# Two-layer transformer with delta, gated-linear and differential attention and experts

A Trainium2 kernel in Tile, and a series of changes to it. Each change is traced through the code, then its result is given.

`run` makes the modulation vectors with `mod_unit` and `mod_a`, normalises the two halves of `x` with `norm_mod`, and passes the result through the layer's attention branches; the second layer ends in `moe`. Products that need accuracy split each operand into a high and a low F32R part, and `mm3` sums three matmuls into PSUM on TensorE, while ScalarE and VectorE do the splits, activations and residuals. In `experts`, `gather` collects tokens for two experts through one-hot matrices, `up` and `down` stream weights in 11 blocks per expert, and `back` scatters the sum into `x`. SBUF tiles share tags: 14 slots of `c`, 8 of `s`, 4 of `d` and one per `con` name, while PSUM has 3 slots of `mm` and 5 of `q`. Tile derives all semaphores from the tile accesses, and a new tile of a full tag waits until an earlier tile's last accessor is done.

## The inputs

The reference program's inputs, by name, type and shape:

~~~text
x: float32 [1, 256, 1024]
c: float32 [1, 1024]
ctx: float32 [1, 256, 1024]
c_ctx: float32 [1024]
w_mod: float32 [2, 1024, 6144]
b_mod: float32 [2, 6144]
norm1_g: float32 [2, 1024]
norm2_g: float32 [2, 1024]
w_in: float32 [2, 1024, 8240]
conv_a: float32 [2, 3, 1536]
a_log: float32 [2, 2, 4]
dt_bias: float32 [2, 2, 4]
gn_a: float32 [2, 128]
w_gate2: float32 [2, 2, 16, 256]
b_gate: float32 [2, 2, 256]
gn_b: float32 [2, 128]
lam_c: float32 [2, 4, 64]
gn_c: float32 [2, 128]
w_o_a: float32 [2, 512, 1024]
w_o_b: float32 [2, 512, 1024]
w_o_c: float32 [2, 512, 1024]
w_out: float32 [2, 1024, 1024]
ffn_w1: float32 [1, 1024, 2816]
ffn_w3: float32 [1, 1024, 2816]
ffn_w2: float32 [1, 2816, 1024]
router_w: float32 [1, 1024, 8]
moe_w1: float32 [1, 8, 1024, 2816]
moe_w3: float32 [1, 8, 1024, 2816]
moe_w2: float32 [1, 8, 2816, 1024]
final_g: float32 [1024]
~~~

## The kernel

This version passes the check below. Parts that the changes do not touch are left out, as marked.

~~~python
import math
from contextlib import ExitStack
import numpy as np
import concourse.bass as bass
import concourse.tile as tile
from concourse import mybir
F32 = mybir.dt.float32
F32R = mybir.dt.float32r
U8 = mybir.dt.uint8
I32 = mybir.dt.int32
AF = mybir.ActivationFunctionType
OP = mybir.AluOpType
AX = mybir.AxisListType
DM = 1024
NT = 512
EPS = 1e-6
LEVELS = (64, 32, 16, 8, 4, 2, 1)
N_CH, N_SM, N_SD = 14, 8, 4
MOE_RAW = (1, 0, 0, 1, 0, 0)
MOE_PART = (1, 1, 1, 0)
def _fm(a, k):
    return a.reshape(k, 128, a.shape[-1]).transpose(1, 0, 2)
def _rows(v):
    return np.broadcast_to(v.reshape(1, -1), (128, v.size))
PAR = {}
def _par_cols():
    o = 0
    sizes = [("cc", 16), ("fin", 8), ("rout", 64)]
    for l in range(2):
        sizes += [(f"bmod{l}", 48), (f"n1{l}", 8), (f"n2{l}", 8), (f"conv{l}", 36), (f"gna{l}", 1),
                  (f"gnb{l}", 1), (f"gnc{l}", 1), (f"alog{l}", 8), (f"dtb{l}", 8), (f"lam{l}", 4)]
    for n, s in sizes:
        PAR[n] = (o, o + s)
        o += s
    return o
PAR_W = _par_cols()
CST = {}
# ... lines 38 to 41 left out
CST_W = max(v[1] for v in CST.values())
def _constants():
# ... lines 44 to 46 left out
    def put(n, v):
        a, b = CST[n]
        c[:v.shape[0], a:b] = v
    put("ident", (t == x).astype(np.float32))
    put("tri0", (t <= x).astype(np.float32))
# ... lines 52 to 57 left out
    for m in range(128):
        if m % 32 < 16:
            perm[m + 16, m] = -1.0
        else:
            perm[m - 16, m] = 1.0
    put("perm", perm)
# ... lines 64 to 68 left out
    for p in range(128):
        ang[p] = (row if p % 64 < 32 else col) * inv[p % 16]
    put("cos", np.cos(ang))
    put("sin", np.sin(ang))
# ... lines 73 to 91 left out
UNITS = ([(0, i) for i in range(2)] + [(512, i) for i in range(2)] + [(1024, i) for i in range(2)]
# ... lines 93 to 95 left out
U_QA, U_KA, U_VA, U_ZA, U_QB, U_KB, U_RB, U_QC, U_KC, U_VB, U_VC, U_G = 0, 2, 4, 6, 8, 9, 10, 12, 14, 16, 18, 20
# ... lines 97 to 102 left out
    def put(n, v):
        p, q = PAR[n]
        par[:, p:q] = v.reshape(128, q - p)
# ... lines 106 to 156 left out
class Prog:
    def __init__(self, tc, I, out, es, dbg=None, stop=None):
        self.tc, self.nc, self.I, self.out, self.dbg, self.stop = tc, tc.nc, I, out, dbg, stop
        self.cp = es.enter_context(tc.tile_pool(name="cst", bufs=1))
        self.st = es.enter_context(tc.tile_pool(name="stream", bufs=1))
        self.wk = es.enter_context(tc.tile_pool(name="work", bufs=1))
        self.pp = es.enter_context(tc.tile_pool(name="psum", bufs=1, space=bass.MemoryType.PSUM))
    def ch(self, shape, name, dt=F32):
        return self.wk.tile([128] + shape, dt, name=name, tag="c", bufs=N_CH)
    def sm(self, shape, name, dt=F32):
        return self.wk.tile([128] + shape, dt, name=name, tag="s", bufs=N_SM)
    def sd(self, shape, name, dt=F32):
        return self.wk.tile([128] + shape, dt, name=name, tag="d", bufs=N_SD)
    def ti(self, shape, name, dt=F32):
        return self.wk.tile([128] + shape, dt, name=name, tag="t", bufs=9)
    def pm(self, shape=(512,), name="pm"):
        return self.pp.tile([128] + list(shape), F32, name=name, tag="mm", bufs=3)
    def pq(self, shape=(512,), name="pq"):
        return self.pp.tile([128] + list(shape), F32, name=name, tag="q", bufs=5)
    def con(self, shape, name, dt=F32):
        return self.cp.tile(shape, dt, name=name, bufs=1)
    def dump(self, name, ap):
        if self.dbg is not None and name in self.dbg:
            self.nc.sync.dma_start(self.dbg[name], ap)
    def load(self, src, shape, tag="raw"):
        n = shape[0]
        if tag == "raw":
            r = self.st.tile([128] + shape, F32, name="raw", tag="raw", bufs=2)
        else:
            r = self.ch(shape, "rawc")
        self.nc.sync.dma_start(r, src.rearrange("p (a b) -> p a b", a=n))
        return r
    def part(self, v):
        nc = self.nc
        h = self.st.tile(list(v.shape), F32R, name="whi", tag="hi", bufs=3)
        l = self.st.tile(list(v.shape), F32R, name="wlo", tag="lo", bufs=3)
        nc.scalar.copy(h, v)
        nc.vector.tensor_sub(l, v, h.bitcast(F32))
        return h, l
    def split(self, hi, lo, src, n_src=None):
        self.nc.scalar.copy(hi, src)
        self.nc.vector.tensor_sub(lo, src, hi.bitcast(F32))
    def mm3(self, p, wh, wl, ah, al, first, last):
        mm = self.nc.tensor.matmul
        mm(p, wh, ah, start=first, stop=False)
        mm(p, wh, al, start=False, stop=False)
        mm(p, wl, ah, start=False, stop=last)
    def setup(self):
        nc, I = self.nc, self.I
        par = self.con([128, PAR_W], "par")
        nc.sync.dma_start(par[:, :PAR["bmod1"][0]], I["par"][:, :PAR["bmod1"][0]])
        self.P = lambda n: par[:, PAR[n][0]:PAR[n][1]]
        cst = self.con([128, CST_W], "cstt")
        nc.sync.dma_start(cst, I["cst"])
        self.C = lambda n: cst[:, CST[n][0]:CST[n][1]]
        self.par = par
        ones = self.con([128, 128], "ones")
        nc.vector.memset(ones, 1.0)
        self.ones = ones
        cb = self.con([128, 4], "cb")
        for k, v in enumerate((EPS, math.log(128 ** -0.5), 1.0, 0.0)):
            nc.vector.memset(cb[:, k:k + 1], v)
        self.eps, self.lnq, self.one, self.zero = (cb[:, k:k + 1] for k in range(4))
        cs = self.con([128, 8, 2], "cs")
        nc.scalar.activation(cs, self.P("cc").rearrange("p (k c) -> p k c", c=2), AF.Silu)
        self.cs = cs
        self.exp_tables()
        self.mod = [self.con([128, 48, 2], f"mod{l}") for l in range(2)]
        self.A = {}
    def setup2(self):
        nc, I = self.nc, self.I
        nc.sync.dma_start(self.par[:, PAR["bmod1"][0]:], I["par"][:, PAR["bmod1"][0]:])
        mk = self.con([128, 900], "mk", U8)
        r = self.st.tile([128, 900], F32, name="raw", tag="raw", bufs=2)
        nc.sync.dma_start(r, I["mk"])
        nc.vector.tensor_copy(mk, r)
        self.mask = mk[:, :896].rearrange("p (d l i) -> p d l i", d=2, l=7)
        self.dmask = mk[:, 896:897]
        wl = self.con([128, 2, 1152], "wlr", F32R)
        for d in range(2):
            r = self.st.tile([128, 1152], F32, name="raw", tag="raw", bufs=2)
            nc.sync.dma_start(r, I["wl"][:, d])
            nc.scalar.copy(wl[:, d], r)
        self.wl = wl
        w2 = self.con([32, 1024], "w2t")
        nc.sync.dma_start(w2, I["w2g"])
        self.w2 = w2
        self.nlam = []
        for l in range(2):
            lam = self.P(f"lam{l}").rearrange("p (a b) -> p a b", a=2)
            t = self.ti([2], "lamt")
            nc.vector.tensor_mul(t, lam[:, :, 0], lam[:, :, 1])
            q = self.pq((2,))
            nc.tensor.matmul(q, self.ones, t, start=True, stop=True)
            s = self.ti([2], "lams")
            nc.scalar.activation(s, q, AF.Exp)
            nl = self.con([128, 1], f"nlam{l}")
            li = 0.8 - 0.6 * math.exp(-0.3 * l)
            nc.vector.tensor_sub(nl, s[:, 1:2], s[:, 0:1])
            nc.vector.tensor_scalar(nl, nl, -li, None, op0=OP.add)
            self.nlam.append(nl)
            g = self.con([128, 1], f"gnc{l}")
            nc.vector.tensor_scalar(g, self.P(f"gnc{l}"), 1.0 - li, None, op0=OP.mult)
            self.A["gnc", l] = g
    def mod_unit(self, l, u):
        nc = self.nc
        w = self.load(self.I["wmod"][l, u], [8, 256])
        p = self.pm()
        for k in range(8):
            nc.tensor.matmul(p[:2, :256], self.cs[:, k], w[:, k], start=k == 0, stop=k == 7)
        r = self.wk.tile([128, 256], F32, name="modr", tag="mr", bufs=2)
        nc.scalar.copy(r[:2], p[:2, :256])
        q = self.pm()
        for a in range(2):
            nc.tensor.transpose(q[:, 2 * a:2 * a + 2], r[:2, a * 128:(a + 1) * 128], self.C("ident")[:2, :2])
        b = self.P(f"bmod{l}")[:, 2 * u:2 * u + 2]
        nc.vector.tensor_add(self.mod[l][:, 2 * u:2 * u + 2, :], q[:, :4].rearrange("p (a b) -> p a b", a=2),
                             b[:, :, None].to_broadcast([128, 2, 2]))
    def mod_a(self, l, i):
        nc = self.nc
        a = self.con([128, 8, 2], f"A{l}{i}")
        s = (1 if i == 1 else 4) * 8
        nc.vector.scalar_tensor_tensor(a, self.mod[l][:, s:s + 8], 1.0,
                                       self.P(f"n{i}{l}")[:, :, None].to_broadcast([128, 8, 2]),
                                       op0=OP.add, op1=OP.mult)
        self.A[l, i] = a
    def exp_tables(self):
        self.tc.keep_in_program_order(self.nc.scalar.preload_act_table_set("natural_log_exp_and_others"))
    def sigmoid(self, dst, x):
        nc = self.nc
        nc.scalar.activation(dst, x, AF.Exp, scale=-1.0)
        nc.scalar.activation(dst, dst, AF.Ln, bias=self.one)
        nc.scalar.activation(dst, dst, AF.Exp, scale=-1.0)
    def rstd(self, ps, n, scale, bias=None):
        nc = self.nc
        t = self.sd([512], "rs")
        nc.scalar.activation(t[:, :n], ps, AF.Ln, bias=self.eps, scale=scale)
        nc.scalar.activation(t[:, :n], t[:, :n], AF.Exp, bias=self.zero if bias is None else bias, scale=-0.5)
        return t
    def norm_stats(self, x):
        nc = self.nc
        p = self.pq()
        for k in range(0, 8, 2):
            sq = self.sd([2, 256], "sq")
            nc.scalar.activation(sq, x[:, k:k + 2], AF.Square)
            for a in range(2):
                nc.tensor.matmul(p[:, :256], self.ones, sq[:, a], start=k + a == 0, stop=k + a == 7)
        return self.rstd(p[:, :256], 256, 1.0 / DM)
    def norm_mod(self, l, i, x, c0):
        nc = self.nc
        A = self.A[l, i]
        s = 0 if i == 1 else 24
        B = self.mod[l][:, s:s + 8]
        n = 512 - c0
        per = 2048 // n
        HH, HL = [], []
        for H, nm in ((HH, "hh"), (HL, "hl")):
            for j in range(8 // per):
                t = self.ch([per, n], nm, F32R)
                H += [t[:, k] for k in range(per)]
        for (a, b, m) in ((0, 256, 1), (256, 512, 0)):
            if a < c0:
                continue
            xs = x[a // 256]
            rs = self.norm_stats(xs)
            v = slice(a - c0, b - c0)
            for k in range(8):
                t = self.sm([512], "nt")
                nc.vector.tensor_mul(t[:, :256], xs[:, k], rs[:, :256])
                nc.scalar.activation(HH[k][:, v], t[:, :256], AF.Identity, bias=B[:, k, m:m + 1],
                                     scale=A[:, k, m:m + 1])
                nc.vector.tensor_scalar(t[:, :256], t[:, :256], A[:, k, m:m + 1], B[:, k, m:m + 1],
                                        op0=OP.mult, op1=OP.add)
                nc.vector.tensor_sub(HL[k][:, v], t[:, :256], HH[k][:, v].bitcast(F32))
        return HH, HL
    def proj(self, l, u, H, c0=0, c1=512):
        hh, hl = H
        w = self.load(self.I["win"][l, u], [8, 256])
        for c in range(2):
            wh, wl = self.part(w[:, :, c * 128:(c + 1) * 128])
            p = self.pm()
            for k in range(8):
                self.mm3(p[:, :c1 - c0], wh[:, k], wl[:, k], hh[k][:, c0:c1], hl[k][:, c0:c1], k == 0, k == 7)
            yield p[:, :c1 - c0]
    def proj_tok(self, l, u, H, dst):
        nc = self.nc
        hh, hl = H
        for c in range(2):
            w = self.load(self.I["win"][l, u + c], [8, 256])
            ws = [self.part(w[:, 4 * j:4 * j + 4]) for j in range(2)]
            for t in range(4):
                p = self.pm()
                s = slice(t * 128, (t + 1) * 128)
                for k in range(8):
                    wh, wl = ws[k // 4]
                    self.mm3(p[:, :256], hh[k][:, s], hl[k][:, s], wh[:, k % 4], wl[:, k % 4], k == 0, k == 7)
                nc.scalar.copy(dst[:, t, c * 256:(c + 1) * 256], p[:, :256])
    def a_proj(self, l, H):
        nc = self.nc
        conv = self.P(f"conv{l}").rearrange("p (c k) -> p c k", k=3)
        T = {}
        for n, u0, c0 in (("k", U_KA, 0), ("v", U_VA, 0), ("q", U_QA, 256 * l)):
            nt = 512 - c0
            T[n] = self.ch([4, nt], n + "T")
            ct = {"q": 0, "k": 4, "v": 8}[n]
            for u in range(2):
                for c, p in enumerate(self.proj(l, u0 + u, H, c0)):
# ... lines 364 to 376 left out
                    if n != "v":
                        sq = self.sd([512], "sq")
                        nc.scalar.activation(sq[:, :nt], d, AF.Square)
                        ps = self.pq()
                        nc.tensor.matmul(ps[:, :nt], self.ones, sq[:, :nt], start=True, stop=True)
                        rs = self.rstd(ps[:, :nt], nt, 1.0, self.lnq if n == "q" else None)
                        nc.vector.tensor_mul(d, d, rs[:, :nt])
        self.T = T
    def small_proj(self, l, H):
        nc = self.nc
        hh, hl = H
        wh, wl = self.part(self.load(self.I["wsm"][l], [8, 48]))
        p = self.pm()
        for k in range(8):
# ... lines 391 to 397 left out
        X = self.sm([4, 16], "X")
# ... lines 399 to 411 left out
        D = {n: self.con([128, 2, 4, 4], n) for n in ("beta", "gc", "negc", "bk", "egl")}
# ... lines 413 to 426 left out
    def a_rows(self, d, tt):
        R = self.pq((4, 128), "R")
        for h in range(4):
            self.nc.tensor.transpose(R[:, h], self.D["gc"][:, d, tt, h:h + 1].to_broadcast([128, 128]),
                                     self.C("ident"))
        return R
    def a_prep(self, l):
# ... lines 434 to 448 left out
        for tt in range(4):
# ... lines 450 to 456 left out
            G = self.pq((4, 128), "G")
            for h in range(4):
                nc.tensor.matmul(G[:, h], T["k"][:, h, cs], T["k"][:, h, cs], start=True, stop=True)
            if out:
                QK = self.pq((4, 128), "QK")
                for h in range(4):
                    nc.tensor.matmul(QK[:, h], T["k"][:, h, cs], T["q"][:, h, qs], start=True, stop=True)
            for d in range(2):
                R = self.a_rows(d, tt)
                E = self.sm([4, 128], "E")
# ... lines 467 to 476 left out
    def a_inv(self, s):
        nc = self.nc
        U = s["U"]
# ... lines 480 to 515 left out
        Q = W1.rearrange("p a i j -> p (a i j)").rearrange("p (d m j) -> p d m j", d=2, m=16)
# ... lines 517 to 526 left out
        for size in (32, 64):
            nm = 512 // size
            for m0 in range(0, 16, nm):
                for d in range(2):
# ... lines 531 to 534 left out
                    V = self.sm([nm, size], "V")
                    rng = []
                    for pr in range(64 // size):
                        r0 = pr * 2 * size
                        lo, hi = slice(r0, r0 + size), slice(r0 + size, r0 + 2 * size)
                        J, K = (lo, hi) if d == 0 else (hi, lo)
# ... lines 541 to 555 left out
    def a_scan(self, l, s):
# ... lines 557 to 561 left out
        S = [None, None]
        wT = {}
        order = [[0, 1, 2, 3], [1, 0, 3, 2]]
        def wt(i, d):
            tt = order[d][i]
            X = self.sm([4, 128], "Xs")
            nc.vector.tensor_mul(X, s["U"][d][:, 4 * tt:4 * tt + 4], bc("negc", d, tt))
            p = self.pq((4, 128), "w")
            for h in range(4):
                mm(p[:, h], s["k"][:, tt, h], X[:, h], start=True, stop=True)
            wT[d] = self.sm([4, 128], "wT")
            nc.scalar.copy(wT[d], p)
        for i in range(4):
            for d in range(2):
# ... lines 576 to 580 left out
                V = self.pq((4, 128), "V")
# ... lines 582 to 591 left out
                if out:
                    vn = self.sm([4, 128], "vn")
                    nc.vector.tensor_mul(vn, V, bc("beta", d, tt))
                    if i:
                        R = self.a_rows(d, tt)
# ... lines 597 to 618 left out
    def head_out(self, l, oT, gn, H, u, name):
# ... lines 620 to 622 left out
        if l == 0:
            yh = self.ch([4, 512], "yh", F32R)
            yl = self.ch([4, 512], "yl", F32R)
        else:
            y = self.ch([2, 4, 256], "yhl", F32R)
            yh, yl = y[:, 0], y[:, 1]
        for h in range(4):
            o = oT[:, h]
            if u is not None and h % 2 == 0:
                pz = self.proj(l, u + h // 2, H, c0)
            sq = self.sd([512], "sq")
            nc.scalar.activation(sq[:, :n], o, AF.Square)
            ps = self.pm()
            nc.tensor.matmul(ps[:, :n], self.ones, sq[:, :n], start=True, stop=True)
            if u is None:
                rs = self.rstd(ps[:, :n], n, 1.0 / 128)
                nc.vector.scalar_tensor_tensor(o, o, gn, rs[:, :n], op0=OP.mult, op1=OP.mult)
            else:
                pv = next(pz)
                z = self.sd([512], "z")
                nc.scalar.activation(z[:, :n], pv, AF.Exp, scale=-1.0)
                nc.vector.scalar_tensor_tensor(o, o, gn, pv, op0=OP.mult, op1=OP.mult)
# ... lines 645 to 648 left out
                nc.vector.tensor_mul(o, o, z[:, :n])
            self.split(yh[:, h], yl[:, h], o)
        if self.dbg is not None and f"{name}{l}" in self.dbg:
            nc.sync.dma_start(self.dbg[f"{name}{l}"][:, :, c0:512], oT)
        return yh, yl
    def delta(self, l, H):
        self.small_proj(l, H)
        self.a_proj(l, H)
        s = self.a_prep(l)
        self.a_inv(s)
        return self.a_scan(l, s)
    def gla_proj(self, l, H):
        nc = self.nc
        q0 = 256 * l
        qk = self.ch([2, 2, 512], "qkB")
        for n, u, c0, sc in ((0, U_QB, q0, 0.125), (1, U_KB, 0, 1.0)):
            for c, p in enumerate(self.proj(l, u, H, c0)):
                nc.scalar.activation(qk[:, n, c, c0:512], p, AF.Copy, scale=sc)
        vB = self.ch([4, 512], "vB")
        self.proj_tok(l, U_VB, H, vB)
        return qk, vB
    def gla(self, l, H, qkv):
        nc = self.nc
        mm = nc.tensor.matmul
        qk, vB = qkv
        oT = self.ch([4, 512 - 256 * l], "oTb")
        S = [None, None]
        G = {}
        bg = self.con([128, 512], "bg")
        nc.sync.dma_start(bg, self.I["bg"][l])
        def logdecay(tt):
            p = self.pq()
            nc.tensor.matmul(p, self.glr[0:32, tt * 128:(tt + 1) * 128], self.w2[:, l * 512:(l + 1) * 512],
                             start=True, stop=True)
            x = self.sm([512], "gx")
            nc.vector.tensor_add(x, p, bg)
            e = self.sm([512], "ge")
            nc.scalar.activation(e, x, AF.Abs)
            nc.scalar.activation(e, e, AF.Exp, scale=-1.0)
            nc.scalar.activation(e, e, AF.Ln, bias=self.one)
            nc.vector.scalar_tensor_tensor(x, x, 0.0, e, op0=OP.min, op1=OP.subtract)
            self.split(gg[:, tt % 2, 0], gg[:, tt % 2, 1], x)
            G[tt] = gg[:, tt % 2]
        for g in range(2):
            out = l == 0 or g == 1
            gg = self.ch([2, 2, 512], "gg", F32R)
            logdecay(2 * g)
            logdecay(2 * g + 1)
            for i in range(2):
                first = g == 0 and i == 0
                last = g == 1 and i == 1
                for d in range(2):
                    t = i if d == 0 else 1 - i
                    tt = 2 * g + t
                    cs = slice(tt * 128, (tt + 1) * 128)
                    Sn = None if last else self.sm([2, 128], "Sb")
                    q = [qk[:, 0, hp, cs] for hp in range(2)]
                    k = [qk[:, 1, hp, cs] for hp in range(2)]
                    rows = [slice(0, 64), slice(64, 128)]
                    egl = [None, None]
                    kq = self.sm([4, 128], "kq")
                    kt, qe = [kq[:, 0], kq[:, 1]], [kq[:, 2], kq[:, 3]]
                    if out:
                        AT = self.sm([2, 2, 128], "ATb")
                        AT = [AT[:, 0], AT[:, 1]]
                        for a, r in enumerate(rows):
                            if d:
                                nc.gpsimd.memset(AT[a], 0.0)
                                continue
                            p = self.pq((2, 128), "dg")
                            for hp in range(2):
                                mm(p[:, hp], k[hp][r], q[hp][r], start=True, stop=True)
                            nc.vector.scalar_tensor_tensor(AT[a], p, 2.0,
                                                           self.C("ident")[:, None].to_broadcast([128, 2, 128]),
                                                           op0=OP.mult, op1=OP.mult)
                    for j, (c0, c1) in enumerate(((0, 3), (3, 6), (6, 9)) if out else ((0, 2),)):
                        FK, FQ = [None, None], [None, None]
                        for hp in range(2):
                            gs = slice(d * 256 + hp * 128, d * 256 + (hp + 1) * 128)
                            f = self.pq((3, 128), "F")
                            w = self.wl[:, d, c0 * 128:c1 * 128]
                            fv = f[:, :c1 - c0]
                            mm(fv, G[tt][:, 0, gs], w, start=True, stop=False)
                            mm(fv, G[tt][:, 1, gs], w, start=False, stop=True)
                            F = self.sm([3, 128], "Fe")
                            nc.scalar.activation(F[:, :c1 - c0], fv, AF.Exp, scale=1.0 / 16)
                            if j == 0:
                                if not last:
                                    kg = self.sm([128], "kg")
                                    nc.vector.tensor_mul(kg, k[hp], F[:, 1])
                                    tp = self.pq((128,), "tp")
                                    nc.tensor.transpose(tp, kg, self.C("ident"))
                                    nc.scalar.copy(kt[hp], tp)
                                    egl[hp] = self.ti([1], "eglb")
                                    nc.gpsimd.tensor_copy(egl[hp], F[:, 0, 127:128] if d == 0 else F[:, 0, 0:1])
                                if out and not first:
                                    nc.vector.tensor_mul(qe[hp], q[hp], F[:, 0])
# ... lines 746 to 792 left out
    def diff_proj(self, l, H):
# ... lines 794 to 796 left out
        T = []
# ... lines 798 to 817 left out
    def diff(self, l, H, qkv):
# ... lines 819 to 822 left out
        for qt in range(2 * l, 4):
# ... lines 824 to 826 left out
            for h in range(4):
# ... lines 828 to 845 left out
                PT = self.sm([4, 128], "PT")
# ... lines 847 to 851 left out
    def residual(self, x, k, p, c0, gate):
        nc = self.nc
        for a, b, m in ((0, 256, 1), (256, 512, 0)):
            if a < c0:
                continue
            xv = x[a // 256][:, k]
            nc.vector.scalar_tensor_tensor(xv, p[:, a - c0:b - c0], gate[:, k, m:m + 1], xv, op0=OP.mult, op1=OP.add)
# ... lines 859 to 881 left out
    def wide(self, l, name, dt=F32):
        n = 512 - 256 * l
        per = 2048 // n
        ts = [self.ch([per, n], name, dt) for _ in range(8 // per)]
        return [ts[k // per][:, k % per] for k in range(8)]
# ... lines 887 to 927 left out
    def route(self, H):
# ... lines 929 to 938 left out
        lt = self.sm([256], "lt")
        nc.scalar.copy(lt[:8], p[:8, :256])
        q = self.pq((2, 8))
        for t in range(2):
            nc.tensor.transpose(q[:, t], lt[:8, t * 128:(t + 1) * 128], self.C("ident")[:8, :8])
        R = {n: self.con([128, 2, 8], n) for n in ("lg", "oh1", "oh2", "sel", "gate", "pos")}
        lg = R["lg"]
        nc.vector.tensor_copy(lg, q)
        self.dump("lg", lg)
        mx = self.ti([2, 2], "mx")
        b8 = lambda a: a[:, :, None].to_broadcast([128, 2, 8])
        e8 = self.C("e8")[:, None].to_broadcast([128, 2, 8])
        for j, oh in enumerate((R["oh1"], R["oh2"])):
            m = mx[:, j]
            nc.vector.tensor_reduce(m, lg, axis=AX.X, op=OP.max)
            nc.vector.tensor_tensor(oh, lg, b8(m), op=OP.is_equal)
            nc.vector.tensor_mul(oh, oh, e8)
            mi = self.ti([2], "mi")
            nc.vector.tensor_reduce(mi, oh, axis=AX.X, op=OP.max)
            nc.vector.tensor_tensor(oh, oh, b8(mi), op=OP.is_equal)
            if j == 0:
                nc.vector.scalar_tensor_tensor(lg, oh, -3.0e38, lg, op0=OP.mult, op1=OP.add)
        w = self.ti([3, 2], "w")
        nc.vector.tensor_sub(w[:, 0], mx[:, 1], mx[:, 0])
# ... lines 963 to 977 left out
        nc.vector.tensor_sub(R["pos"], q[:, 0:2], sel)
        R["most"] = self.con([128, 1], "most")
        nc.vector.tensor_reduce(R["most"], q[:, 2], axis=AX.X, op=OP.max)
        self.R = R
        ht = []
        for n, h in enumerate((hh, hl)):
            t_ = self.ch([2, 1024], "ht", F32R)
            for t in range(2):
                for j in range(2):
                    p = self.pq((4, 128))
                    for k in range(4):
                        nc.tensor.transpose(p[:, k], h[4 * j + k][:, t * 128:(t + 1) * 128].bitcast(F32),
                                            self.C("ident"))
                    nc.scalar.copy(t_[:, t, j * 512:(j + 1) * 512], p.rearrange("p a b -> p (a b)"))
            ht.append(t_)
        self.ht = ht
    def raw_tag(self):
        self.n_raw = (self.n_raw + 1) % len(MOE_RAW)
        return "raw" if MOE_RAW[self.n_raw] else "c"
    def part_moe(self, v):
        self.n_part = (self.n_part + 1) % len(MOE_PART)
        if MOE_PART[self.n_part]:
            return self.part(v)
        nc = self.nc
        t = self.ch([2] + list(v.shape[1:]), "wp", F32R)
        h, l = t[:, 0], t[:, 1]
        nc.scalar.copy(h, v)
        nc.vector.tensor_sub(l, v, h.bitcast(F32))
        return h, l
    def experts(self, base, x):
        nc, R = self.nc, self.R
        mm = nc.tensor.matmul
        pos = R["pos"]
        if base:
            pos = self.ti([2, 8], "pos2")
            nc.vector.tensor_scalar(pos, R["pos"], -float(base), None, op0=OP.add)
        def gather(e):
            oh = self.sm([2, 2, 128], "oh", F32R)
            for t in range(2):
                for a in range(2):
                    nc.vector.tensor_scalar(oh[:, t, a], self.C("iota"), pos[:, t, e + a:e + a + 1],
                                            R["sel"][:, t, e + a:e + a + 1], op0=OP.is_equal, op1=OP.mult)
            ohT = self.sm([2, 256], "ohT", F32R)
            p = self.pm((2, 256))
            for a in range(2):
                for t in range(2):
                    nc.tensor.transpose(p[:, a, t * 128:(t + 1) * 128], oh[:, t, a].bitcast(F32), self.C("ident"))
            nc.scalar.copy(ohT, p)
            q = self.pm((2,))
            for a in range(2):
                for t in range(2):
                    mm(q[:, a:a + 1], oh[:, t, a].bitcast(F32), R["gate"][:, t, e + a:e + a + 1],
                       start=t == 0, stop=t == 1)
            gs = self.ti([2], "gs")
            nc.vector.tensor_copy(gs, q)
            hg = [self.ch([8, 256], "hg", F32R) for n in range(2)]
            G[e // 2] = hg, ohT, gs
            for k in range(0, 8, 2):
                for n in range(2):
                    p = self.pm((2, 256))
                    for a in range(2):
                        f = (k + a) * 128
                        for t in range(2):
                            mm(p[:, a], self.ht[n][:, t, f:f + 128], oh[:, t].rearrange("p a b -> p (a b)"),
                               start=t == 0, stop=t == 1)
                    nc.scalar.copy(hg[n][:, k:k + 2], p)
                yield
        def up(e, fb):
            hg = G[e // 2][0]
            es = slice((e % 2) * 128, (e % 2 + 1) * 128)
            p = self.pm()
            for j in range(2):
                w = self.load(self.I["m13"][e, fb, j], [4, 512], self.raw_tag())
                for k in range(4):
                    if k % 2 == 0:
                        wh, wl = self.part_moe(w[:, k:k + 2])
                    kk = 4 * j + k
                    self.mm3(p, hg[0][:, kk, es], hg[1][:, kk, es], wh[:, k % 2], wl[:, k % 2], kk == 0, kk == 7)
            s = self.sm([256], "ms")
            nc.scalar.activation(s, p[:, :256], AF.Silu)
            nc.vector.tensor_mul(s, s, p[:, 256:])
            return s
        def down(e, fb, s):
            if fb == 0:
                Y[e] = [self.pq((512,), "y") for _ in range(2)]
            tp = self.pq((2, 128), "tp")
            for a in range(2):
                nc.tensor.transpose(tp[:, a], s[:, a * 128:(a + 1) * 128], self.C("ident"))
            m = self.sm([2, 2, 128], "mt", F32R)
            nc.scalar.copy(m[:, 0], tp)
            nc.vector.tensor_sub(m[:, 1], tp, m[:, 0].bitcast(F32))
            w = self.load(self.I["m2"][e, fb], [2, 1024], self.raw_tag())
            for a in range(2):
                wh, wl = self.part_moe(w[:, a])
                for b in range(2):
                    bs = slice(b * 512, (b + 1) * 512)
                    self.mm3(Y[e][b], m[:, 0, a], m[:, 1, a], wh[:, bs], wl[:, bs],
                             fb == 0 and a == 0, fb == 10 and a == 1)
        def back(e):
            ohT, gs = G[e // 2][1:]
            for b in range(2):
                f = self.sm([512], "yf")
                nc.vector.tensor_scalar(f, Y[e][b], gs[:, e % 2:e % 2 + 1], None, op0=OP.mult)
                yh, yl = self.sm([512], "yh", F32R), self.sm([512], "yl", F32R)
                self.split(yh, yl, f)
                for c in range(2):
                    p = self.pm((2, 256))
                    for a in range(2):
                        fs = slice((2 * c + a) * 128, (2 * c + a + 1) * 128)
                        mm(p[:, a], yh[:, fs], ohT[:, e % 2], start=True, stop=False)
                        mm(p[:, a], yl[:, fs], ohT[:, e % 2], start=False, stop=True)
                    for a in range(2):
                        k = 4 * b + 2 * c + a
                        nc.vector.scalar_tensor_tensor(x[:, k], p[:, a], self.mod[1][:, 40 + k, 0:1], x[:, k],
                                                       op0=OP.mult, op1=OP.add)
        G, Y = {}, {}
# ... lines 1094 to 1096 left out
        for e in range(8):
            for fb in range(11):
# ... lines 1099 to 1106 left out
                if nxt:
                    next(nxt, None)
            if e == 6 and not base:
                R["cnt"] = self.con([128, 1], "cnt", I32)
                self.tc.keep_in_program_order(nc.vector.tensor_copy(R["cnt"], R["most"]))
        down(*prev)
        back(7)
    def moe(self, x, H):
        nc, tc = self.nc, self.tc
        self.route(H)
        self.n_raw = self.n_part = 0
        self.experts(0, x)
        with tc.If(nc.values_load(self.R["cnt"][0:1, 0:1], min_val=0, max_val=256) > 128):
            self.experts(128, x)
    def load_x(self):
        x = [self.ch([8, 256], f"x{j}") for j in range(2)]
        for j in range(2):
            self.nc.sync.dma_start(x[j], self.I["x"][j])
        return x
    def run(self):
# ... lines 1127 to 1129 left out
        for u in range(8):
            self.mod_unit(0, u)
        self.mod_a(0, 1)
        self.setup2()
        for l in range(2):
            H = self.norm_mod(l, 1, x, 0)
# ... lines 1136 to 1138 left out
            for u in range(8, 24):
                self.mod_unit(l, u)
            self.mod_a(l, 2)
            if l == 0:
                for u in range(8):
# ... lines 1144 to 1169 left out
            if l == 0:
                H = self.norm_mod(l, 2, x, 0)
# ... lines 1172 to 1177 left out
            else:
                H = self.norm_mod(l, 2, x, 256)
# ... lines 1180 to 1188 left out
def program(tc, I, out, dbg=None, stop=None):
    with ExitStack() as es:
        Prog(tc, I, out, es, dbg, stop).run()
def kernel(**inputs):
# ... lines 1193 to 1197 left out
    for name, a in packed.items():
        a = np.ascontiguousarray(a)
        arrays[f"in_{name}_dram"] = a
        args[name] = nc.dram_tensor(f"in_{name}_dram", a.shape, mybir.dt.from_np(a.dtype), kind="ExternalInput").ap()
    out = nc.dram_tensor("out_0_dram", (128, 8, 256), F32, kind="ExternalOutput").ap()
# ... lines 1203 to 1208 left out
~~~

## The check

Each version is built for the chip and then run in the instruction-level simulator with its race detector on. The run must end, and the outputs must be finite and agree with the reference within bounds. A version can fail by a data race (a PSUM bank conflict among them), a semaphore race, a deadlock, NaN or inf, wrong values, a read of memory that it has not written, or a refusal by the build. The simulator fills memory that was never written with NaN and refuses most reads of bytes that still belong to an earlier tile. Tile gives a tile its slot at its first write; tiles of one tag take their slots in the order in which the code first writes them, while other ready work may be reordered; a deadlock over slots is found when the kernel is built.

## Change 1, to the kernel above

~~~diff
--- before.py
+++ after.py
@@ -264,7 +264,7 @@
         p = self.pm()
         for k in range(8):
             nc.tensor.matmul(p[:2, :256], self.cs[:, k], w[:, k], start=k == 0, stop=k == 7)
-        r = self.wk.tile([128, 256], F32, name="modr", tag="mr", bufs=2)
+        r = self.sd([256], "modr")
         nc.scalar.copy(r[:2], p[:2, :256])
         q = self.pm()
         for a in range(2):
@@ -676,9 +676,11 @@
         G = {}
         bg = self.con([128, 512], "bg")
         nc.sync.dma_start(bg, self.I["bg"][l])
+        w2 = self.con([32, 512], "w2t")
+        nc.sync.dma_start(w2, self.I["w2g"][:, l * 512:(l + 1) * 512])
         def logdecay(tt):
             p = self.pq()
-            nc.tensor.matmul(p, self.glr[0:32, tt * 128:(tt + 1) * 128], self.w2[:, l * 512:(l + 1) * 512],
+            nc.tensor.matmul(p, self.glr[0:32, tt * 128:(tt + 1) * 128], w2,
                              start=True, stop=True)
             x = self.sm([512], "gx")
             nc.vector.tensor_add(x, p, bg)
@@ -1063,7 +1065,7 @@
             tp = self.pq((2, 128), "tp")
             for a in range(2):
                 nc.tensor.transpose(tp[:, a], s[:, a * 128:(a + 1) * 128], self.C("ident"))
-            m = self.sm([2, 2, 128], "mt", F32R)
+            m = self.sd([2, 2, 128], "mt", F32R)
             nc.scalar.copy(m[:, 0], tp)
             nc.vector.tensor_sub(m[:, 1], tp, m[:, 0].bitcast(F32))
             w = self.load(self.I["m2"][e, fb], [2, 1024], self.raw_tag())
@@ -1076,9 +1078,9 @@
         def back(e):
             ohT, gs = G[e // 2][1:]
             for b in range(2):
-                f = self.sm([512], "yf")
+                f = self.sd([512], "yf")
                 nc.vector.tensor_scalar(f, Y[e][b], gs[:, e % 2:e % 2 + 1], None, op0=OP.mult)
-                yh, yl = self.sm([512], "yh", F32R), self.sm([512], "yl", F32R)
+                yh, yl = self.sd([512], "yh", F32R), self.sd([512], "yl", F32R)
                 self.split(yh, yl, f)
                 for c in range(2):
                     p = self.pm((2, 256))
~~~

The change moves `modr`, `mt`, `yf`, `yh` and `yl` to tag `d`, and makes `gla` load its layer's half of `w2g` into its own `w2t`. Two things are to be checked: whether the four slots of tag `d` hold all tiles live at once in `down` and `back`, and whether each `w2t` gets its slot with no reader of the earlier `w2t` left.

`mt` is written by `nc.scalar.copy(m[:, 0], tp)` and the subtraction after it, and its last readers are the twelve matmuls of the same `down` call. In `back`, each `b` writes `yf`, `yh` and `yl`; `yf` ends with the subtraction in `split`, the other two with the eight matmuls of that `b`. `modr` ends with the two transposes of its own `mod_unit`. None of these functions yields, so one tile is live in `down`, three in `back` and one in `mod_unit`. Four slots hold them, each tile being 512 floats or less.

`con` gives `w2t` one slot, sized for `[32, 1024]`. In `setup2` that tile is only loaded, since `logdecay` now reads the local `w2`. Layer 0's load takes the slot when the `setup2` load has ended. Its readers are four matmuls, for `2 * g` and `2 * g + 1` with two values of `g`, and none of them needs layer 1's tile, so that load gets the slot afterwards. The loaded columns `l * 512:(l + 1) * 512` are those the old slice named.

Verdict: it passes the check.

Result: the version passed the check.

## Change 2, on top of change 1

~~~diff
--- before.py
+++ after.py
@@ -15,9 +15,9 @@
 NT = 512
 EPS = 1e-6
 LEVELS = (64, 32, 16, 8, 4, 2, 1)
-N_CH, N_SM, N_SD = 14, 8, 4
-MOE_RAW = (1, 0, 0, 1, 0, 0)
-MOE_PART = (1, 1, 1, 0)
+N_CH, N_SM, N_SD = 14, 8, 6
+MOE_RAW = (1, 0, 0, 0)
+MOE_PART = 3
 def _fm(a, k):
     return a.reshape(k, 128, a.shape[-1]).transpose(1, 0, 2)
 def _rows(v):
@@ -238,9 +238,6 @@
             nc.sync.dma_start(r, I["wl"][:, d])
             nc.scalar.copy(wl[:, d], r)
         self.wl = wl
-        w2 = self.con([32, 1024], "w2t")
-        nc.sync.dma_start(w2, I["w2g"])
-        self.w2 = w2
         self.nlam = []
         for l in range(2):
             lam = self.P(f"lam{l}").rearrange("p (a b) -> p a b", a=2)
@@ -997,14 +994,13 @@
         self.n_raw = (self.n_raw + 1) % len(MOE_RAW)
         return "raw" if MOE_RAW[self.n_raw] else "c"
     def part_moe(self, v):
-        self.n_part = (self.n_part + 1) % len(MOE_PART)
-        if MOE_PART[self.n_part]:
+        self.n_part = (self.n_part + 1) % (3 + len(self.places))
+        if self.n_part < 3:
             return self.part(v)
-        nc = self.nc
-        t = self.ch([2] + list(v.shape[1:]), "wp", F32R)
-        h, l = t[:, 0], t[:, 1]
-        nc.scalar.copy(h, v)
-        nc.vector.tensor_sub(l, v, h.bitcast(F32))
+        t = self.places[self.n_part - 3]
+        h, l = (t[:, i].rearrange("p (a b) -> p a b", a=v.shape[1]) if len(v.shape) == 3 else t[:, i]
+                for i in range(2))
+        self.split(h, l, v)
         return h, l
     def experts(self, base, x):
         nc, R = self.nc, self.R
@@ -1013,13 +1009,17 @@
         if base:
             pos = self.ti([2, 8], "pos2")
             nc.vector.tensor_scalar(pos, R["pos"], -float(base), None, op0=OP.add)
+        self.places = [self.ch([2, 1024], "wp", F32R) for _ in range(MOE_PART)]
+        big = [self.ch([8, 256], "hg", F32R) for _ in range(2)]
+        HG = [[[t[:, k:k + 2] for k in range(0, 8, 2)] for t in big],
+              [[self.sm([2, 256], "hg", F32R) for _ in range(4)] for _ in range(2)]]
         def gather(e):
-            oh = self.sm([2, 2, 128], "oh", F32R)
+            oh = self.sd([2, 2, 128], "oh", F32R)
             for t in range(2):
                 for a in range(2):
                     nc.vector.tensor_scalar(oh[:, t, a], self.C("iota"), pos[:, t, e + a:e + a + 1],
                                             R["sel"][:, t, e + a:e + a + 1], op0=OP.is_equal, op1=OP.mult)
-            ohT = self.sm([2, 256], "ohT", F32R)
+            ohT = self.sd([2, 256], "ohT", F32R)
             p = self.pm((2, 256))
             for a in range(2):
                 for t in range(2):
@@ -1032,7 +1032,7 @@
                        start=t == 0, stop=t == 1)
             gs = self.ti([2], "gs")
             nc.vector.tensor_copy(gs, q)
-            hg = [self.ch([8, 256], "hg", F32R) for n in range(2)]
+            hg = HG[e // 2 % 2]
             G[e // 2] = hg, ohT, gs
             for k in range(0, 8, 2):
                 for n in range(2):
@@ -1042,7 +1042,7 @@
                         for t in range(2):
                             mm(p[:, a], self.ht[n][:, t, f:f + 128], oh[:, t].rearrange("p a b -> p (a b)"),
                                start=t == 0, stop=t == 1)
-                    nc.scalar.copy(hg[n][:, k:k + 2], p)
+                    nc.scalar.copy(hg[n][k // 2], p)
                 yield
         def up(e, fb):
             hg = G[e // 2][0]
@@ -1054,8 +1054,8 @@
                     if k % 2 == 0:
                         wh, wl = self.part_moe(w[:, k:k + 2])
                     kk = 4 * j + k
-                    self.mm3(p, hg[0][:, kk, es], hg[1][:, kk, es], wh[:, k % 2], wl[:, k % 2], kk == 0, kk == 7)
-            s = self.sm([256], "ms")
+                    self.mm3(p, hg[0][kk // 2][:, kk % 2, es], hg[1][kk // 2][:, kk % 2, es], wh[:, k % 2], wl[:, k % 2], kk == 0, kk == 7)
+            s = self.sd([256], "ms")
             nc.scalar.activation(s, p[:, :256], AF.Silu)
             nc.vector.tensor_mul(s, s, p[:, 256:])
             return s
~~~

The change raises `N_SD` to 6, keeps three lasting `places` for split weights, holds `hg` in two alternating lasting sets, moves `oh`, `ohT` and `ms` to tag `d`, and drops the `w2` load in `setup2`. Two things are to be checked: whether tag `s` needs no slot beyond the eight `hg` tiles inside `experts`, and whether six slots of tag `d` cover `ohT` beside its shorter-lived tiles.

`HG[1]` builds two times four tiles with `self.sm`, which is all of `N_SM = 8`. `gather(2)` writes them first and `up(7, 10)` reads them last. In that span `oh`, `ohT` and `ms` now come from `self.sd`, where `mt`, `yf`, `yh` and `yl` already are, so the printed tiles of `gather`, `up`, `down` and `back` ask tag `s` for no ninth slot. `hg[n][kk // 2][:, kk % 2]` is the old column `kk` in both sets.

An `ohT` lasts until `back` of its pair's second expert; with the pair gathered ahead, two are live. `ms` ends with the transposes that stand before `mt`'s first write, and `oh` with `gather`'s fourth trip. `down` adds `mt`, an `oh` and one newer `ms`, five in all. `back` adds `yf`, `yh` and `yl`, also five, which leaves one of six for an `oh`; a newer `ms` is freed by transposes that wait only for a `tp`.

Tag `c` holds three `places`, two `big`, two `ht` and at most two `x`, nine of fourteen, beside one `rawc` at a time in code order.

Verdict: it passes the check.

Result: the version passed the check.

## Change 3, to the kernel above

~~~diff
--- before.py
+++ after.py
@@ -272,14 +272,15 @@
         b = self.P(f"bmod{l}")[:, 2 * u:2 * u + 2]
         nc.vector.tensor_add(self.mod[l][:, 2 * u:2 * u + 2, :], q[:, :4].rearrange("p (a b) -> p a b", a=2),
                              b[:, :, None].to_broadcast([128, 2, 2]))
-    def mod_a(self, l, i):
-        nc = self.nc
-        a = self.con([128, 8, 2], f"A{l}{i}")
+    def mod_a(self, l, i, k0=0, k1=8):
+        nc = self.nc
+        if (l, i) not in self.A:
+            self.A[l, i] = self.con([128, 8, 2], f"A{l}{i}")
         s = (1 if i == 1 else 4) * 8
-        nc.vector.scalar_tensor_tensor(a, self.mod[l][:, s:s + 8], 1.0,
-                                       self.P(f"n{i}{l}")[:, :, None].to_broadcast([128, 8, 2]),
+        n = k1 - k0
+        nc.vector.scalar_tensor_tensor(self.A[l, i][:, k0:k1], self.mod[l][:, s + k0:s + k1], 1.0,
+                                       self.P(f"n{i}{l}")[:, k0:k1, None].to_broadcast([128, n, 2]),
                                        op0=OP.add, op1=OP.mult)
-        self.A[l, i] = a
     def exp_tables(self):
         self.tc.keep_in_program_order(self.nc.scalar.preload_act_table_set("natural_log_exp_and_others"))
     def sigmoid(self, dst, x):
@@ -314,15 +315,13 @@
             for j in range(8 // per):
                 t = self.ch([per, n], nm, F32R)
                 H += [t[:, k] for k in range(per)]
-        for (a, b, m) in ((0, 256, 1), (256, 512, 0)):
-            if a < c0:
-                continue
-            xs = x[a // 256]
-            rs = self.norm_stats(xs)
-            v = slice(a - c0, b - c0)
-            for k in range(8):
+        halves = [(a, m, x[a // 256]) for a, m in ((0, 1), (256, 0)) if a >= c0]
+        rs = [self.norm_stats(xs) for _, _, xs in halves]
+        for k in range(8):
+            for (a, m, xs), r in zip(halves, rs):
+                v = slice(a - c0, a - c0 + 256)
                 t = self.sm([512], "nt")
-                nc.vector.tensor_mul(t[:, :256], xs[:, k], rs[:, :256])
+                nc.vector.tensor_mul(t[:, :256], xs[:, k], r[:, :256])
                 nc.scalar.activation(HH[k][:, v], t[:, :256], AF.Identity, bias=B[:, k, m:m + 1],
                                      scale=A[:, k, m:m + 1])
                 nc.vector.tensor_scalar(t[:, :256], t[:, :256], A[:, k, m:m + 1], B[:, k, m:m + 1],
@@ -676,9 +675,11 @@
         G = {}
         bg = self.con([128, 512], "bg")
         nc.sync.dma_start(bg, self.I["bg"][l])
+        w2 = self.con([32, 512], "w2t")
+        nc.sync.dma_start(w2, self.I["w2g"][:, l * 512:(l + 1) * 512])
         def logdecay(tt):
             p = self.pq()
-            nc.tensor.matmul(p, self.glr[0:32, tt * 128:(tt + 1) * 128], self.w2[:, l * 512:(l + 1) * 512],
+            nc.tensor.matmul(p, self.glr[0:32, tt * 128:(tt + 1) * 128], w2,
                              start=True, stop=True)
             x = self.sm([512], "gx")
             nc.vector.tensor_add(x, p, bg)
~~~

The change lets `mod_a` fill a column range, makes `norm_mod` compute both halves' statistics before one loop over `k`, and gives `gla` a per-layer `w2t` load. Two things are to be checked: whether the four slots of tag `d` hold the first `rs` through the second `norm_stats`, and whether `w2t` can pass from the `setup2` tile to those of `gla` with every reader served.

`norm_stats` writes four `sq` tiles of tag `d` in turn; each ends with its two matmuls, which are coded before the next `sq`. `rstd` then writes one `rs`. With both statistics first, the first `rs` stands beside one `sq`, and afterwards beside the second `rs`: two of four slots. The loop over `k` makes only `nt`, from tag `s`, and first writes the tiles of `HH` and `HL` in the old order. Each half keeps its `m`, its `x[a // 256]` and its columns, 0 and 256 for `c0 = 0`, or 0 alone for `c0 = 256`.

`mod_a` with its defaults writes columns 0 to 8 of one tile under the key `(l, i)`, the same values as the old form.

`w2t` has one slot, through `bufs=1` in `con`. The `setup2` tile is only loaded, because `logdecay` now names the local `w2`. Layer 0's load waits for that transfer, and its four `logdecay` matmuls read `[32, 512]` against `self.glr[0:32, ...]`. They use nothing of layer 1's tile, so they finish, free the slot, and layer 1's load follows.

Verdict: it passes the check.

Result: the version passed the check.

## Change 4, on top of change 1

~~~diff
--- before.py
+++ after.py
@@ -264,7 +264,7 @@
         p = self.pm()
         for k in range(8):
             nc.tensor.matmul(p[:2, :256], self.cs[:, k], w[:, k], start=k == 0, stop=k == 7)
-        r = self.sd([256], "modr")
+        r = self.wk.tile([128, 256], F32, name="modr", tag="mr", bufs=2)
         nc.scalar.copy(r[:2], p[:2, :256])
         q = self.pm()
         for a in range(2):
@@ -676,11 +676,9 @@
         G = {}
         bg = self.con([128, 512], "bg")
         nc.sync.dma_start(bg, self.I["bg"][l])
-        w2 = self.con([32, 512], "w2t")
-        nc.sync.dma_start(w2, self.I["w2g"][:, l * 512:(l + 1) * 512])
         def logdecay(tt):
             p = self.pq()
-            nc.tensor.matmul(p, self.glr[0:32, tt * 128:(tt + 1) * 128], w2,
+            nc.tensor.matmul(p, self.glr[0:32, tt * 128:(tt + 1) * 128], self.w2[:, l * 512:(l + 1) * 512],
                              start=True, stop=True)
             x = self.sm([512], "gx")
             nc.vector.tensor_add(x, p, bg)
@@ -1013,13 +1011,16 @@
         if base:
             pos = self.ti([2, 8], "pos2")
             nc.vector.tensor_scalar(pos, R["pos"], -float(base), None, op0=OP.add)
+        big = [self.ch([8, 256], "hg", F32R) for _ in range(2)]
+        HG = [[[t[:, k:k + 2] for k in range(0, 8, 2)] for t in big],
+              [[self.sm([2, 256], "hg", F32R) for _ in range(4)] for _ in range(2)]]
         def gather(e):
-            oh = self.sm([2, 2, 128], "oh", F32R)
+            oh = self.sd([2, 2, 128], "oh", F32R)
             for t in range(2):
                 for a in range(2):
                     nc.vector.tensor_scalar(oh[:, t, a], self.C("iota"), pos[:, t, e + a:e + a + 1],
                                             R["sel"][:, t, e + a:e + a + 1], op0=OP.is_equal, op1=OP.mult)
-            ohT = self.sm([2, 256], "ohT", F32R)
+            ohT = self.sd([2, 256], "ohT", F32R)
             p = self.pm((2, 256))
             for a in range(2):
                 for t in range(2):
@@ -1032,7 +1033,7 @@
                        start=t == 0, stop=t == 1)
             gs = self.ti([2], "gs")
             nc.vector.tensor_copy(gs, q)
-            hg = [self.ch([8, 256], "hg", F32R) for n in range(2)]
+            hg = HG[e // 2 % 2]
             G[e // 2] = hg, ohT, gs
             for k in range(0, 8, 2):
                 for n in range(2):
@@ -1042,7 +1043,7 @@
                         for t in range(2):
                             mm(p[:, a], self.ht[n][:, t, f:f + 128], oh[:, t].rearrange("p a b -> p (a b)"),
                                start=t == 0, stop=t == 1)
-                    nc.scalar.copy(hg[n][:, k:k + 2], p)
+                    nc.scalar.copy(hg[n][k // 2], p)
                 yield
         def up(e, fb):
             hg = G[e // 2][0]
@@ -1054,8 +1055,8 @@
                     if k % 2 == 0:
                         wh, wl = self.part_moe(w[:, k:k + 2])
                     kk = 4 * j + k
-                    self.mm3(p, hg[0][:, kk, es], hg[1][:, kk, es], wh[:, k % 2], wl[:, k % 2], kk == 0, kk == 7)
-            s = self.sm([256], "ms")
+                    self.mm3(p, hg[0][kk // 2][:, kk % 2, es], hg[1][kk // 2][:, kk % 2, es], wh[:, k % 2], wl[:, k % 2], kk == 0, kk == 7)
+            s = self.sd([256], "ms")
             nc.scalar.activation(s, p[:, :256], AF.Silu)
             nc.vector.tensor_mul(s, s, p[:, 256:])
             return s
~~~

The change restores `modr`'s own tag and the `self.w2` operand, holds `hg` in two alternating lasting sets, and moves `oh`, `ohT` and `ms` to tag `d`. Two things are to be checked: whether tag `s` serves only the eight `hg` tiles while they are live, and whether the four slots of tag `d` cover `yf`, `yh` and `yl` beside every live `ohT`.

`HG[1]` takes eight tiles from `self.sm`, equal to `N_SM`. `oh`, `ohT` and `ms` move to `self.sd`, and `mt`, `yf`, `yh` and `yl` are there in the version it starts from. In the printed lines of `experts` only `hg` stays in tag `s`, so this place holds.

Tag `d` has four slots. `prev` carries each `down` one trip past its `up`, as the closing `down(*prev)` and `back(7)` show, so `back(1)` falls after the trips of expert 1. `gather(2)` is stepped by `next(nxt, None)` at trip ends, before `up(2, 0)` looks up `G[1]`, and its first step writes `ohT`. At `back(1)` the `ohT` of pairs 0 and 1 hold two slots, `yf` the third and `yh` the fourth.

`yl` is first written by `split`'s subtraction, which also reads `yf` and `yh`, so neither is free before it. Pair 0's `ohT` is read by `back(1)`'s matmuls, half of which need `yl`. Pair 1's is read in `back(2)` and `back(3)`, whose tiles queue behind `yl`. No slot returns.

Verdict: it deadlocks.

Result: the version deadlocked.

~~~text
DeadlockException: Deadlock detected!
Tile yl_16860 (needed by I-16862, InstTensorTensor from kernel.py::198) is waiting for a slot of tag 'd' of pool 'work' (bufs=4); all of that tag's slots are held by ohT_14847, ohT_16123, yf_16857, yh_16859.
Tile whi_16952 (needed by I-16954, InstTensorCopy from kernel.py::193) is waiting for a slot of tag 'hi' of pool 'stream' (bufs=3); all of that tag's slots are held by whi_16900, whi_16910, whi_16931.
Tile raw_17122 (needed by I-17123, InstDMACopy from kernel.py::187) is waiting for a slot of tag 'raw' (without tag= or offset=, a tile's tag is its name) of pool 'stream' (bufs=2); all of that tag's slots are held by raw_16973, raw_17047.
If the tiles on a line above must be live at the same time, raise bufs= for their tag or give some of them another tag.
[cut]
~~~

## Change 5, on top of change 1

~~~diff
--- before.py
+++ after.py
@@ -238,9 +238,6 @@
             nc.sync.dma_start(r, I["wl"][:, d])
             nc.scalar.copy(wl[:, d], r)
         self.wl = wl
-        w2 = self.con([32, 1024], "w2t")
-        nc.sync.dma_start(w2, I["w2g"])
-        self.w2 = w2
         self.nlam = []
         for l in range(2):
             lam = self.P(f"lam{l}").rearrange("p (a b) -> p a b", a=2)
@@ -1013,13 +1010,16 @@
         if base:
             pos = self.ti([2, 8], "pos2")
             nc.vector.tensor_scalar(pos, R["pos"], -float(base), None, op0=OP.add)
+        big = [self.ch([8, 256], "hg", F32R) for _ in range(2)]
+        HG = [[[t[:, k:k + 2] for k in range(0, 8, 2)] for t in big],
+              [[self.sm([2, 256], "hg", F32R) for _ in range(4)] for _ in range(2)]]
         def gather(e):
-            oh = self.sm([2, 2, 128], "oh", F32R)
+            oh = self.sd([2, 2, 128], "oh", F32R)
             for t in range(2):
                 for a in range(2):
                     nc.vector.tensor_scalar(oh[:, t, a], self.C("iota"), pos[:, t, e + a:e + a + 1],
                                             R["sel"][:, t, e + a:e + a + 1], op0=OP.is_equal, op1=OP.mult)
-            ohT = self.sm([2, 256], "ohT", F32R)
+            ohT = self.sd([2, 256], "ohT", F32R)
             p = self.pm((2, 256))
             for a in range(2):
                 for t in range(2):
@@ -1032,7 +1032,7 @@
                        start=t == 0, stop=t == 1)
             gs = self.ti([2], "gs")
             nc.vector.tensor_copy(gs, q)
-            hg = [self.ch([8, 256], "hg", F32R) for n in range(2)]
+            hg = HG[e // 2 % 2]
             G[e // 2] = hg, ohT, gs
             for k in range(0, 8, 2):
                 for n in range(2):
@@ -1042,7 +1042,7 @@
                         for t in range(2):
                             mm(p[:, a], self.ht[n][:, t, f:f + 128], oh[:, t].rearrange("p a b -> p (a b)"),
                                start=t == 0, stop=t == 1)
-                    nc.scalar.copy(hg[n][:, k:k + 2], p)
+                    nc.scalar.copy(hg[n][k // 2], p)
                 yield
         def up(e, fb):
             hg = G[e // 2][0]
@@ -1054,8 +1054,8 @@
                     if k % 2 == 0:
                         wh, wl = self.part_moe(w[:, k:k + 2])
                     kk = 4 * j + k
-                    self.mm3(p, hg[0][:, kk, es], hg[1][:, kk, es], wh[:, k % 2], wl[:, k % 2], kk == 0, kk == 7)
-            s = self.sm([256], "ms")
+                    self.mm3(p, hg[0][kk // 2][:, kk % 2, es], hg[1][kk // 2][:, kk % 2, es], wh[:, k % 2], wl[:, k % 2], kk == 0, kk == 7)
+            s = self.sd([256], "ms")
             nc.scalar.activation(s, p[:, :256], AF.Silu)
             nc.vector.tensor_mul(s, s, p[:, 256:])
             return s
~~~

The change drops the `w2` load from `setup2`, holds `hg` in two alternating lasting sets, and moves `oh`, `ohT` and `ms` to tag `d`. Two things are to be checked: whether the four slots of tag `d` cover the tiles of `gather`, `up`, `down` and `back` that are live together, and whether every reader of the gate weights takes the `w2t` loaded in `gla`.

Seven kinds of tile now share tag `d` inside `experts`, and `N_SD` is 4. An `ohT` is written in its `gather`'s first step and read by `back` for both experts of the pair. `gather` is a generator stepped at the end of a trip, and `up(2, 0)` needs `G[1]`, so pair 1's `ohT` is written during the trips before expert 2. `back(1)` needs `down(1, 10)`, which `prev` delays by a trip. Two `ohT` are therefore live when `back(1)` starts.

Its first `b` gives `yf` and `yh` the other two slots. `self.split(yh, yl, f)` then needs a fifth for `yl`. Its `tensor_sub` is the last reader of `yf` and also reads `yh`, so both wait on `yl`. The scatter matmuls that end pair 0's `ohT` include those on `yl`, and pair 1's `ohT` waits for `back(3)`, behind them in the tag. All four holders depend on the waiting tile, which is a deadlock.

The second place holds: `logdecay` reads the local `w2` that `gla` loads, four matmuls per layer, before the next load reuses the slot.

Verdict: it deadlocks.

Result: the version deadlocked.

~~~text
DeadlockException: Deadlock detected!
Tile yl_16862 (needed by I-16864, InstTensorTensor from kernel.py::198) is waiting for a slot of tag 'd' of pool 'work' (bufs=4); all of that tag's slots are held by ohT_14849, ohT_16125, yf_16859, yh_16861.
Tile whi_16954 (needed by I-16956, InstTensorCopy from kernel.py::193) is waiting for a slot of tag 'hi' of pool 'stream' (bufs=3); all of that tag's slots are held by whi_16902, whi_16912, whi_16933.
Tile raw_17124 (needed by I-17125, InstDMACopy from kernel.py::187) is waiting for a slot of tag 'raw' (without tag= or offset=, a tile's tag is its name) of pool 'stream' (bufs=2); all of that tag's slots are held by raw_16975, raw_17049.
If the tiles on a line above must be live at the same time, raise bufs= for their tag or give some of them another tag.
[cut]
~~~
